# A change to a kernel

A Trainium2 kernel in raw Bass for eight cores. Each change is traced through the code before it is run; then its result is given, and at the end why.

## The inputs

From the reference program:

~~~python
D_MODEL = 1024
BATCH = 8
SEQ = 2048
DEPTH = 2
NORM_EPS = 1e-6
FFN_HALF = 0.5
D_FF = 2816
A_HEAD_DIM = 64
A_WIDTH = D_MODEL // 2
A_HEADS = A_WIDTH // A_HEAD_DIM
W_LORA = 64
A_LORA = 64
G_LORA = 128
GN_EPS = 64e-5
A_PROJ = 3 * A_WIDTH + W_LORA + A_LORA + G_LORA
A_SPLITS = (A_WIDTH, 2 * A_WIDTH, 3 * A_WIDTH, 3 * A_WIDTH + W_LORA,
            3 * A_WIDTH + W_LORA + A_LORA)
B_WIDTH = D_MODEL // 2
B_BLOCKS = 8
B_BLOCK_DIM = B_WIDTH // B_BLOCKS
CONV_WIDTH = 4
LRU_C = 8.0
IN_PROJ = A_PROJ + 2 * B_WIDTH
C_HEAD_DIM = 64
C_HEADS = D_MODEL // C_HEAD_DIM
C_WIDTH = C_HEADS * C_HEAD_DIM
Q_BLOCK = 128
def setup_inputs(seed: int = 0) -> dict:
    key = jax.random.key(seed)
    keys = iter(jax.random.split(key, 64))
    f32 = jnp.float32
    def nrm(shape, scale):
        return scale * jax.random.normal(next(keys), shape, f32)
    def gain(n):
        return 1.0 + nrm((n,), 0.05)
    def ffn_params(prefix, d):
        d[prefix + "_pre_g"] = gain(D_MODEL)
        d[prefix + "_post_g"] = gain(D_MODEL)
        d[prefix + "_w_in"] = nrm((D_MODEL, 2 * D_FF), D_MODEL ** -0.5)
        d[prefix + "_w_out"] = nrm((D_FF, D_MODEL), D_FF ** -0.5)
    d = {"x": nrm((BATCH, SEQ, D_MODEL), 1.0)}
    ffn_params("l0_ffn1", d)
    d["l0_mix_pre_g"] = gain(D_MODEL)
    d["l0_mix_post_g"] = gain(D_MODEL)
    d["l0_w_in"] = nrm((D_MODEL, IN_PROJ), D_MODEL ** -0.5)
    d["l0_mu"] = jax.random.uniform(next(keys), (A_PROJ,), f32, 0.0, 1.0)
    d["l0_w0"] = jnp.linspace(-6.0, -1.0, A_WIDTH, dtype=f32) + nrm((A_WIDTH,), 0.1)
    d["l0_w2"] = nrm((W_LORA, A_WIDTH), 0.1)
    d["l0_a0"] = nrm((A_WIDTH,), 0.1)
    d["l0_a2"] = nrm((A_LORA, A_WIDTH), A_LORA ** -0.5)
    d["l0_g2"] = nrm((G_LORA, A_WIDTH), G_LORA ** -0.5)
    d["l0_k_k"] = 0.85 + nrm((A_WIDTH,), 0.02)
    d["l0_k_a"] = 1.0 + nrm((A_WIDTH,), 0.02)
    d["l0_r_k"] = nrm((A_HEADS, A_HEAD_DIM), 0.1)
    d["l0_lnx_g"] = gain(A_WIDTH)
    d["l0_lnx_b"] = nrm((A_WIDTH,), 0.02)
    d["l0_conv_w"] = nrm((CONV_WIDTH, B_WIDTH), CONV_WIDTH ** -0.5)
    d["l0_conv_b"] = nrm((B_WIDTH,), 0.02)
    d["l0_gate_a_w"] = nrm((B_BLOCKS, B_BLOCK_DIM, B_BLOCK_DIM), B_BLOCK_DIM ** -0.5)
    d["l0_gate_a_b"] = nrm((B_WIDTH,), 0.02)
    d["l0_gate_x_w"] = nrm((B_BLOCKS, B_BLOCK_DIM, B_BLOCK_DIM), B_BLOCK_DIM ** -0.5)
    d["l0_gate_x_b"] = nrm((B_WIDTH,), 0.02)
    a_pow = jax.random.uniform(next(keys), (B_WIDTH,), f32, 0.9, 0.999) ** (1.0 / LRU_C)
    d["l0_lambda"] = jnp.log(a_pow) - jnp.log1p(-a_pow)
    d["l0_w_out"] = nrm((A_WIDTH + B_WIDTH, D_MODEL), (A_WIDTH + B_WIDTH) ** -0.5)
    ffn_params("l0_ffn2", d)
    ffn_params("l1_ffn1", d)
    d["l1_mix_pre_g"] = gain(D_MODEL)
    d["l1_mix_post_g"] = gain(D_MODEL)
    d["l1_w_qkv"] = nrm((D_MODEL, 3 * C_WIDTH), D_MODEL ** -0.5)
    d["l1_w_out"] = nrm((C_WIDTH, D_MODEL), C_WIDTH ** -0.5)
    ffn_params("l1_ffn2", d)
    return d
~~~

## The kernel

This version passes the check below. Parts that the changes do not touch are left out, as marked.

~~~python
import math
from contextlib import ExitStack
import numpy as np
import concourse.bass as bass
import concourse.mybir as mybir
from concourse.bass_utils import run_bass_kernel_spmd
F32 = mybir.dt.float32
BF16 = mybir.dt.bfloat16
AF = mybir.ActivationFunctionType
ALU = mybir.AluOpType
AX = mybir.AxisListType
SEQ = 2048
DM = 1024
DFF = 2816
NJ = 22
NORM_EPS = 1e-6
GN_EPS = 64e-5
NEG_EXP_HALF = -0.6065306597126334
N_CORES = 8
HS = (slice(0, 64), slice(64, 128))
class Sig:
    def __init__(self, name, sem, known):
        self.name, self.sem, self.known = name, sem, known
        self.n, self.at = 0, {}
    def inc(self, key, by=1):
        self.n += by
        self.at[key] = self.n
        return self.sem, by
    def __call__(self, key):
        return self.sem, (1 if self.known is None else self.known[key])
class Sigs:
    def __init__(self, nc, es, known):
        self.nc, self.es, self.known, self.all = nc, es, known, {}
    def __call__(self, name):
        if name not in self.all:
            sem = self.es.enter_context(self.nc.semaphore("s_" + name))
            self.all[name] = Sig(name, sem, None if self.known is None else self.known[name])
        return self.all[name]
class Eng:
    def __init__(self, e):
        self.e, self.past = e, {}
    def wait_ge(self, sem, value):
        if self.past.get(sem.name, 0) < value:
            self.past[sem.name] = value
            self.e.wait_ge(sem, value)
class Background:
    def __init__(self, out):
        self.out, self.q = out, []
    def add(self, chain, period=2):
        self.q.append([chain, period, period])
    def step(self, item):
        for st in item[0]:
            if st is None:
                return
            self.out.append(st)
        self.q.remove(item)
    def tick(self):
        for item in list(self.q):
            item[2] -= 1
            if item[2] <= 0:
                item[2] = item[1]
                self.step(item)
    def drain(self):
        while self.q:
            for item in list(self.q):
                self.step(item)
def ffn_order(k, ffns):
    out = []
    bg = Background(out)
    jobs = [2 * f + b for f in ffns for b in range(2)]
    def pre(ji):
        for sb in range(2):
            n = k.norm("ht", (ji, sb))
            yield ("sq", n, "x", (ji, sb))
            yield None
            yield ("stat", n)
            yield None
            yield ("std", n)
            yield None
            yield ("ht", n, ji, sb, 0)
            yield None
            yield ("ht", n, ji, sb, 1)
    def post(ji):
        for sb in range(2):
            n = k.norm("post", (("f", ji, sb), 7))
            yield ("sq", n, "y", (ji, sb))
            yield None
            yield ("stat", n)
            yield None
            yield ("std", n)
            yield None
            for d2 in range(4):
                if d2 > 0:
                    yield None
                yield ("post", n, ji, sb, d2)
# ... lines 96 to 115 left out
def up_index(ji, g, jj, sb):
    return ((ji * 2 + g) * 11 + jj) * 2 + sb
def down_index(ji, g, dc, sb):
    return ((ji * 2 + g) * 8 + dc) * 2 + sb
def act_square(k, n, src):
    if n >= 2:
        k.act.wait_ge(*k.s("stat")(n - 2))
    k.nc.scalar.activation(out=k.SQ[n % 2][:, :, :], in_=src, func=AF.Square).then_inc(*k.s("sq").inc(n))
def pe_stat(k, n):
    k.pe.wait_ge(*k.s("sq")(n))
    if n >= 2:
        k.pe.wait_ge(*k.s("std")(n - 2))
    for kc in range(8):
        mm = k.nc.tensor.matmul(k.PS[6 + n % 2][:, :], lhsT=k.ones_m[:, :], rhs=k.SQ[n % 2][:, kc, :],
                                start=(kc == 0), stop=(kc == 7))
    mm.then_inc(*k.s("stat").inc(n))
def act_std(k, n):
    k.act.wait_ge(*k.s("stat")(n))
    if n >= 2:
        k.act.wait_ge(*k.s(k.RSTD_USE[n - 2][0])(k.RSTD_USE[n - 2][1]))
    k.nc.scalar.activation(out=k.RSTD[n % 2][:, :], in_=k.PS[6 + n % 2][:, :], func=AF.Ln,
                           bias=k.eps[:, 0:1]).then_inc(*k.s("std").inc(n))
    k.act.wait_ge(*k.s("std")(n))
    k.nc.scalar.activation(out=k.RSTD[n % 2][:, :], in_=k.RSTD[n % 2][:, :], func=AF.Exp,
                           scale=-0.5).then_inc(*k.s("rstd").inc(n))
def pool_ffn(k, order):
    for st in order:
# ... lines 143 to 159 left out
    pe, mm = k.pe, k.nc.tensor.matmul
    for st in order:
# ... lines 162 to 198 left out
    for st in order:
# ... lines 200 to 228 left out
def dve_ffn(k, order):
    dve, nc = k.dve, k.nc
    for st in order:
# ... lines 232 to 263 left out
        elif st[0] == "post":
# ... lines 265 to 269 left out
            dve_post(k, n, k.YT, slice(sb * 512, (sb + 1) * 512), tok, k.GPOST[ji // 2], d2, ("f", ji, sb),
                     k.s("xadd"), (ji, sb, d2))
def dve_post(k, n, yt, cols, tok, gi, d2, key, done, done_key):
    for dc in (2 * d2, 2 * d2 + 1):
        v = k.nc.vector.scalar_tensor_tensor(
            out=yt[:, dc, cols], in0=yt[:, dc, cols], scalar=k.gains[:, gi, dc:dc + 1],
            in1=k.RSTD[n % 2][:, :], op0=ALU.mult, op1=ALU.mult)
        v.then_inc(*k.s("post").inc((key, dc)))
    for dc in (2 * d2, 2 * d2 + 1):
        k.dve.wait_ge(*k.s("post")((key, dc)))
        v = k.nc.vector.tensor_tensor(out=k.XT[:, dc, tok:tok + 512], in0=k.XT[:, dc, tok:tok + 512],
                                      in1=yt[:, dc, cols], op=ALU.add)
    v.then_inc(*done.inc(done_key))
LRU_STEPS = ((("xb0", 0), -0.10), (("xb0", 1), -0.10), (("xb0", 2), -0.10), (("xb0", 3), -0.10),
# ... lines 284 to 303 left out
    for st, tb, c in out:
        if st in ("px", "pg", "lo"):
# ... lines 306 to 312 left out
def sp_spill(k):
    for tb in range(4):
        cols = slice(tb * 512, (tb + 1) * 512)
        for d2 in range(4):
            k.sp.wait_ge(*k.s("xadd")((tb // 2, tb % 2, d2)))
            for kc in (2 * d2, 2 * d2 + 1):
                k.nc.sync.dma_start(out=k.spill[:, kc, cols], in_=k.XT[:, kc, cols]
                                    ).then_inc(*k.s(f"spill{tb}").inc("all", 16))
def sp_lru(k):
    nc = k.nc
    nc.sync.dma_start(out=k.PL, in_=k.D["l0_pl"][:, :].rearrange("p (c n) -> p c n", c=4)).then_inc(*k.s("pl").inc(0, 16))
    nc.sync.dma_start(out=k.PH[:, :, :], in_=k.D["l0_ph"][:, :].rearrange("p (h n) -> p h n", h=4)
                      ).then_inc(*k.s("ph").inc(0, 16))
    nc.sync.dma_start(out=k.MUL[:, :], in_=k.D["l0_mul"][:, :]).then_inc(*k.s("mul").inc(0, 16))
    nc.sync.dma_start(out=k.LNG[:, :, :], in_=k.D["l0_lnx"][:, :].rearrange("p (n c) -> p n c", n=2)
                      ).then_inc(*k.s("lnx").inc(0, 16))
    nc.sync.wait_ge(*k.s("lnx")(0))
# ... lines 330 to 350 left out
    for hp in range(3):
        nc.gpsimd.dma_start(out=k.WH[hp], in_=k.D["l0_w_hp"][hp].rearrange("p (kc n) -> p kc n", kc=8)
                            ).then_inc(*k.s(f"wh{hp}").inc(0, 16))
    for st, tb, c in order:
# ... lines 355 to 372 left out
    pe, mm = k.pe, k.nc.tensor.matmul
    def to_bank(key):
        b, emptied = k.LFILL[key]
        if emptied is not None:
            pe.wait_ge(*k.s(emptied[0])(emptied[1]))
        return k.PS[b]
    for st, tb, c in order:
        tok = slice(tb * 512, (tb + 1) * 512)
        if st == "stat":
            pe_stat(k, c)
        elif st in ("px", "pg"):
# ... lines 384 to 406 left out
def act_lru(k, order):
    act, f, oa, ov = k.act, k.nc.scalar.activation, k.s("oa"), k.s("ov")
    for st, tb, c in order:
        lp, la, lv, lg = (k.s(f"{x}{c % 4}") for x in ("lp", "la", "lv", "lg"))
        t = k.L[c % 4]
        bank = lambda name: k.PS[k.LFILL[(name, tb, c)][0]][:, :]
# ... lines 413 to 457 left out
        elif st == "fin":
            tok = slice(tb * 512, (tb + 1) * 512)
            act.wait_ge(*ov((tb, c, "st")))
            if c == 0:
                f(out=k.TWAL[64:128, tok], in_=k.MXL[0][64:128, :], func=AF.Copy)
                f(out=k.TWAL[0:64, tok], in_=k.MXL[0][0:64, :], func=AF.Tanh).then_inc(*oa.inc((tb, c, "fin")))
            else:
                f(out=k.SGL[:, tok], in_=k.MXL[1], func=AF.Sigmoid).then_inc(*oa.inc((tb, c, "fin")))
        elif st == "a":
            act.wait_ge(*la((tb, "R")))
# ... lines 468 to 472 left out
def dve_lru(k, order):
    dve, v, oa, ov = k.dve, k.nc.vector, k.s("oa"), k.s("ov")
    for st, tb, c in order:
# ... lines 476 to 511 left out
        elif st == "lo":
# ... lines 513 to 518 left out
            v.scalar_tensor_tensor(out=k.MXL[c][:, 0:1], in0=bank[:, 0:1], scalar=om, in1=last, op0=ALU.mult,
                                   op1=ALU.add).then_inc(*ov.inc((tb, c, "c0")))
            v.scalar_tensor_tensor(out=k.MXL[c][:, 1:512], in0=bank[:, 1:512], scalar=om, in1=tm[:, 0:511], op0=ALU.mult,
                                   op1=ALU.add).then_inc(*ov.inc((tb, c, "st")))
            dve.wait_ge(*ov((tb, c, "c0")))
            v.tensor_copy(out=last, in_=tm[:, 511:512]).then_inc(*ov.inc((tb, c, "cl")))
        elif st == "sq":
# ... lines 526 to 544 left out
def dve_const(k):
# ... lines 546 to 554 left out
    v.memset(k.BLK[0:64, 0:64], 1.0)
    v.memset(k.BLK[64:128, 64:128], 1.0).then_inc(*ov.inc("blk"))
    dve.wait_ge(*ov("blk"))
    v.tensor_scalar(out=k.BLKM[:, :], in0=k.BLK[:, :], scalar1=1.0 / 64, scalar2=None, op0=ALU.mult)
    for hp in range(4):
# ... lines 560 to 562 left out
    for hp in range(4):
# ... lines 564 to 572 left out
    bg = Background(out)
    def chain(tb):
        n = k.norm("post", (("o", m, tb), 7))
        yield ("sq", n, tb)
        yield None
        yield ("stat", n)
        yield None
        yield ("std", n)
        yield None
        for d2 in range(4):
            if d2 > 0:
                yield None
            yield ("post", n, tb, d2)
# ... lines 586 to 593 left out
def pe_outproj(k, m, order):
    pe, mm = k.pe, k.nc.tensor.matmul
    for st in order:
        if st[0] == "stat":
            pe_stat(k, st[1])
        elif st[0] == "proj":
# ... lines 600 to 604 left out
            for kc in range(8):
                v = mm(k.PS[4 + i % 2][:, :], lhsT=k.WO[:, kc, dc * 128:(dc + 1) * 128],
                       rhs=k.OT[:, kc, tb * 512:(tb + 1) * 512], start=(kc == 0), stop=(kc == 7))
            v.then_inc(*k.s("oproj").inc(i))
def act_outproj(k, m, order):
    act = k.act
    for st in order:
# ... lines 612 to 617 left out
        elif st[0] == "proj":
            _, tb, dc = st
            i = (m * 4 + tb) * 8 + dc
            act.wait_ge(*k.s("oproj")(i))
            if tb >= 2:
                act.wait_ge(*k.s("oadd")((m, tb - 2, dc // 2)))
            k.nc.scalar.activation(out=k.YTO[tb % 2][:, dc, :], in_=k.PS[4 + i % 2][:, :],
                                   func=AF.Copy).then_inc(*k.s("oy").inc(i))
def dve_outproj(k, m, order):
    for st in order:
        if st[0] == "post":
            _, n, tb, d2 = st
            k.dve.wait_ge(*k.s("rstd")(n))
            if m == 0:
                k.dve.wait_ge(*k.s(f"xback{tb}")("all"))
            dve_post(k, n, k.YTO[tb % 2], slice(0, 512), tb * 512, k.GMIX[m] + 1, d2, ("o", m, tb),
                     k.s("oadd"), (m, tb, d2))
AUNITS = [(g, hp, kt) for g in range(4) for hp in range(8) for kt in range(4 * g + 3, -1, -1)]
AFIRST = {(g, hp): AUNITS.index((g, hp, 4 * g + 3)) for g in range(4) for hp in range(8)}
ALAST = {(g, hp): AUNITS.index((g, hp, 0)) for g in range(4) for hp in range(8)}
def mixer1_order(k):
    out = []
    bg = Background(out)
    def norm(what, g, use):
        k.AN_USE.append(use)
        n = len(k.AN_USE) - 1
        return n, [("asq", n, what, g), None, ("astat", n), None, ("arstd", n, g), None]
    def pre(g):
        n, steps = norm("x", g, ("aht", g))
        yield from steps
        for half in range(2):
            yield ("aht", n, g, half)
            yield None
        for blk in range(4):
            for tp in range(2):
                yield ("pv", g, blk, tp)
                if tp == 1:
                    yield ("ldw", wq_index(g, blk, 0) + 3)
                yield None
            for hp in (2 * blk, 2 * blk + 1):
                yield ("pk", g, hp)
                yield None
                yield ("pq", g, hp)
                yield ("ldw", wq_index(g, blk, 1 + hp % 2) + 3)
                yield None
    def post(g):
        for dc in range(8):
            yield ("oproj", g, dc)
            yield ("ldwo", g * 8 + dc + 3)
            yield None
        n, steps = norm("y", g, ("apost", (g, 7)))
        yield from steps
        for d2 in range(4):
            yield ("apost", n, g, d2)
            yield None
    out.extend([("ldw", 0), ("ldw", 1), ("ldw", 2), ("ldwo", 0), ("ldwo", 1), ("ldwo", 2)])
    def after_first(rest):
        yield from rest
        yield from pre(1)
    first = pre(0)
    while not (out[-1][0] == "ldw" and out[-2] == ("pq", 0, 1)):
        st = next(first)
        if st is not None:
            out.append(st)
    out.extend([("kv", 0, 0), ("kv", 0, 1), ("qk", 0)])
    for i in range(len(AUNITS) + 2):
        if i + 1 < len(AUNITS):
            g, hp, kt = AUNITS[i + 1]
            if hp == 0 and kt == 4 * g + 3:
                bg.drain()
            out.append(("qk", i + 1))
        if i < len(AUNITS):
            g, hp, kt = AUNITS[i]
            if hp == 0 and kt == 4 * g + 3:
                if g < 3:
                    bg.add(pre(g + 1) if g > 0 else after_first(first), 1 if g < 2 else 2)
            out.append(("e", i))
        if i >= 2:
            out.append(("av", i - 2))
            g, hp, kt = AUNITS[i - 2]
            if kt == 0:
                out.append(("otev", g, hp))
                if hp == 7 and g < 3:
                    bg.add(post(g), 1 if g == 0 else 2)
                g2, hp2 = (g, hp + 2) if hp < 6 else (g + 1, hp - 6)
                if g2 < 4:
                    if hp2 < 2 and ("pq", g2, 7) not in out:
                        bg.drain()
# ... lines 706 to 719 left out
    for st in out:
        if st[0] in ("pv", "pk", "pq", "oproj", "astat"):
            k.SHARED_BANK[st] = emptied
            emptied = ("arms", st[1]) if st[0] == "astat" else ("aoprojev" if st[0] == "oproj" else st[0] + "ev", st[1:])
    return out
def wq_index(g, blk, r):
    return g * 12 + 3 * blk + r
def aunit(i):
    g, hp, kt = AUNITS[i]
    d = kt - 4 * g
    return g, hp, kt, d, max(d, 0) * 128
def sp_mixer1(k, order):
    sp, nc = k.sp, k.nc
    for st in order:
        if st[0] == "pk":
            _, g, hp = st
            i = g * 8 + hp
            sp.wait_ge(*k.s("pkev")((g, hp)))
            nc.sync.dma_start(out=k.kdram[hp, :, g * 512:(g + 1) * 512], in_=k.KST[i % 4][:, :]
                              ).then_inc(*k.s(f"kst{i % 4}").inc(i, 16))
        elif st[0] == "pv":
            _, g, blk, tp = st
            i = (g * 4 + blk) * 2 + tp
            sp.wait_ge(*k.s("pvev")((g, blk, tp)))
            for tt in range(2):
                nc.sync.dma_start(out=k.vdram[2 * blk:2 * blk + 2, :, 4 * g + 2 * tp + tt, :].rearrange("h p c -> p h c"),
                                  in_=k.VST[i % 4][:, tt, :].rearrange("p (h c) -> p h c", h=2)
                                  ).then_inc(*k.s(f"vst{i % 4}").inc(i, 16))
        elif st[0] == "kv":
            _, g, hp = st
            slot, j = hp % 2, g * 8 + hp
            if j >= 2:
                sp.wait_ge(*k.s("av")(ALAST[((j - 2) // 8, (j - 2) % 8)]))
            sp.wait_ge(*k.s(f"kst{j % 4}")(j))
            for tp in range(2):
                i = (g * 4 + hp // 2) * 2 + tp
                sp.wait_ge(*k.s(f"vst{i % 4}")(i))
            nc.sync.dma_start(out=k.KB[slot][:, 0:(g + 1) * 512], in_=k.kdram[hp, :, 0:(g + 1) * 512]
                              ).then_inc(*k.s(f"kld{slot}").inc(j, 16))
            nc.sync.dma_start(out=k.VB[slot][:, 0:4 * g + 4, :], in_=k.vdram[hp, :, 0:4 * g + 4, :]
                              ).then_inc(*k.s(f"vld{slot}").inc(j, 16))
def pool_mixer1(k, order):
    pool, nc = k.pool, k.nc
    pool.wait_ge(*k.s("zb")(0))
    nc.gpsimd.affine_select(out=k.NEGM[:, :], in_=k.ZB[:, :], pattern=[[1, 128]], compare_op=ALU.is_gt, fill=-30000.0,
                            base=0, channel_multiplier=-1).then_inc(*k.s("negm").inc(0))
    for st in order:
        if st[0] == "ldw" and st[1] < 48:
            n = st[1]
            (g, b), r = divmod((n - 3) // 3, 4), n % 3
            if n >= 3:
                pool.wait_ge(*(k.s("pv")((g, b, 1)) if r == 0 else k.s("pq")((g, 2 * b + r - 1))))
            b = n // 3 % 4
            src = k.wv_d[b] if r == 0 else k.wqk_d[2 * b + r - 1]
            nc.gpsimd.dma_start(out=k.WQ[n % 3][:, :, :], in_=src.rearrange("p (kc c) -> p kc c", kc=8)
                                ).then_inc(*k.s(f"wq{n % 3}").inc(n, 16))
        elif st[0] == "ldwo" and st[1] < 32:
            n = st[1]
            if n >= 3:
                pool.wait_ge(*k.s("aoproj")(((n - 3) // 8, (n - 3) % 8)))
            nc.gpsimd.dma_start(out=k.WOS[n % 3][:, :, :], in_=k.wo1_d[n % 8].rearrange("p (kc c) -> p kc c", kc=8)
                                ).then_inc(*k.s(f"wos{n % 3}").inc(n, 16))
        elif st[0] == "asq" and st[1] not in (0, 7):
            _, n, what, g = st
            pool.wait_ge(*k.s("astat")(n - 1))
            if what == "y":
                pool.wait_ge(*k.s("aoprojev")((g, 7)))
            src = k.XT[:, :, g * 512:(g + 1) * 512] if what == "x" else k.YT1[:, :, :]
            for kc in range(8):
                v = nc.gpsimd.tensor_tensor(out=k.ASQ[:, kc, :], in0=src[:, kc, :], in1=src[:, kc, :], op=ALU.mult)
            v.then_inc(*k.s("asqp").inc(n))
def pe_mixer1(k, order):
    pe, mm = k.pe, k.nc.tensor.matmul
    bank = k.P8[:, 7, :]
    for st in order:
        kind = st[0]
        if kind in ("pv", "pk", "pq", "oproj", "astat"):
            if k.SHARED_BANK[st] is not None:
                pe.wait_ge(*k.s(k.SHARED_BANK[st][0])(k.SHARED_BANK[st][1]))
        if kind == "astat":
            n = st[1]
            pe.wait_ge(*k.s("asqa" if n in (0, 7) else "asqp")(n))
            for kc in range(8):
                m = mm(bank, lhsT=k.ones_m[:, :], rhs=k.ASQ[:, kc, :], start=(kc == 0), stop=(kc == 7))
            m.then_inc(*k.s("astat").inc(n))
        elif kind == "pv":
            _, g, blk, tp = st
            n = wq_index(g, blk, 0)
            pe.wait_ge(*k.s(f"wq{n % 3}")(n))
            pe.wait_ge(*k.s("aht")(g))
            for tt in range(2):
                tok = (2 * tp + tt) * 128
                for kc in range(8):
                    m = mm(bank[:, tt * 256:(tt + 1) * 256], lhsT=k.HTQ[:, kc, tok:tok + 128], rhs=k.WQ[n % 3][:, kc, :],
                           start=(kc == 0), stop=(kc == 7))
            m.then_inc(*k.s("pv").inc(st[1:]))
        elif kind in ("pk", "pq"):
            _, g, hp = st
            n = wq_index(g, hp // 2, 1 + hp % 2)
            c0 = 0 if kind == "pq" else 128
            pe.wait_ge(*k.s(f"wq{n % 3}")(n))
            for kc in range(8):
                m = mm(bank, lhsT=k.WQ[n % 3][:, kc, c0:c0 + 128], rhs=k.HTQ[:, kc, :], start=(kc == 0), stop=(kc == 7))
            m.then_inc(*k.s(kind).inc(st[1:]))
        elif kind == "oproj":
            _, g, dc = st
            n = g * 8 + dc
            pe.wait_ge(*k.s(f"wos{n % 3}")(n))
            pe.wait_ge(*k.s("otev")((g, 7)))
            for kc in range(8):
                m = mm(bank, lhsT=k.WOS[n % 3][:, kc, :], rhs=k.OTQ[g % 2][:, kc, :], start=(kc == 0), stop=(kc == 7))
            m.then_inc(*k.s("aoproj").inc(st[1:]))
        elif kind == "qk":
            i = st[1]
            g, hp, kt, d, c0 = aunit(i)
            z = 2 * (i % 3)
            pe.wait_ge(*k.s(f"kld{hp % 2}")(g * 8 + hp))
# ... lines 837 to 864 left out
        elif kind == "av":
# ... lines 866 to 869 left out
            if d == 3:
                if j > 0:
                    pe.wait_ge(*k.s("otev")(((j - 1) // 8, (j - 1) % 8)))
                mm(k.P8[:, 6, :], lhsT=k.zeros[:, 0:128], rhs=k.ones_bf[:, :], start=True, stop=True)
            pe.wait_ge(*k.s("att")(i))
            for h in range(2):
                m = mm(k.P8[HS[h], 6, c0:512], lhsT=k.VB[hp % 2][:, kt, HS[h]], rhs=k.ATT[i % 3][:, h, c0:512],
                       start=False, stop=True, skip_group_check=True)
            m.then_inc(*k.s("av").inc(i))
def act_mixer1(k, order):
    act, f = k.act, k.nc.scalar.activation
    for st in order:
        kind = st[0]
        if kind == "asq" and st[1] in (0, 7):
            _, n, what, g = st
            if n > 0:
                act.wait_ge(*k.s("astat")(n - 1))
            if what == "y":
                act.wait_ge(*k.s("aoprojev")((g, 7)))
            f(out=k.ASQ[:, :, :], in_=k.XT[:, :, g * 512:(g + 1) * 512] if what == "x" else k.YT1[:, :, :],
              func=AF.Square).then_inc(*k.s("asqa").inc(n))
        elif kind == "arstd":
            n = st[1]
            act.wait_ge(*k.s("astat")(n))
            if n >= 2:
                act.wait_ge(*k.s(k.AN_USE[n - 2][0])(k.AN_USE[n - 2][1]))
            f(out=k.ARSTD[n % 2][:, :], in_=k.P8[:, 7, :], func=AF.Ln, bias=k.eps[:, 0:1]).then_inc(*k.s("arms").inc(n))
            act.wait_ge(*k.s("arms")(n))
            f(out=k.ARSTD[n % 2][:, :], in_=k.ARSTD[n % 2][:, :], func=AF.Exp, scale=-0.5).then_inc(*k.s("arstd").inc(n))
# ... lines 899 to 924 left out
def sums_later(i):
    g, hp, kt, d, c0 = aunit(i)
    return d != 3 and kt != 0
def dve_mixer1(k, order):
# ... lines 929 to 932 left out
    bank = k.P8[:, 7, :]
    for st in order:
        kind = st[0]
        if kind == "aht":
            _, n, g, half = st
            dve.wait_ge(*k.s("arstd")(n))
            if g > 0:
                dve.wait_ge(*k.s("pq")((g - 1, 7)))
            for kc in range(4 * half, 4 * half + 4):
                m = v.scalar_tensor_tensor(out=k.HTQ[:, kc, :], in0=k.XT[:, kc, g * 512:(g + 1) * 512],
                                           scalar=k.gains[:, k.GMIX[1], kc:kc + 1], in1=k.ARSTD[n % 2][:, :],
                                           op0=ALU.mult, op1=ALU.mult)
            if half == 1:
                m.then_inc(*k.s("aht").inc(g))
        elif kind == "pv":
            _, g, blk, tp = st
            i = (g * 4 + blk) * 2 + tp
            dve.wait_ge(*k.s("pv")(st[1:]))
            if i >= 4:
                dve.wait_ge(*k.s(f"vst{i % 4}")(i - 4))
            v.tensor_copy(out=k.VST[i % 4][:, :, :], in_=bank.rearrange("p (a b) -> p a b", a=2)
                          ).then_inc(*k.s("pvev").inc(st[1:]))
        elif kind == "pk":
            _, g, hp = st
            i = g * 8 + hp
            dve.wait_ge(*k.s("pk")(st[1:]))
            if i >= 4:
                dve.wait_ge(*k.s(f"kst{i % 4}")(i - 4))
            v.tensor_copy(out=k.KST[i % 4][:, :], in_=bank).then_inc(*k.s("pkev").inc(st[1:]))
        elif kind == "pq":
            _, g, hp = st
            dve.wait_ge(*k.s("pq")(st[1:]))
            if g >= 2:
                dve.wait_ge(*k.s("qk")(ALAST[(g - 2, hp)]))
            v.tensor_scalar(out=k.QT[g % 2][:, hp, :], in0=bank, scalar1=0.125, scalar2=None,
                            op0=ALU.mult).then_inc(*k.s("pqev").inc(st[1:]))
        elif kind == "otev":
            _, g, hp = st
            dve.wait_ge(*k.s("av")(ALAST[(g, hp)]))
            if g >= 2:
                dve.wait_ge(*k.s("aoproj")((g - 2, 7)))
            v.tensor_copy(out=k.OTQ[g % 2][:, hp, :], in_=k.P8[:, 6, :]).then_inc(*k.s("otev").inc((g, hp)))
        elif kind == "oproj":
            _, g, dc = st
            dve.wait_ge(*k.s("aoproj")(st[1:]))
            if g > 0:
                dve.wait_ge(*k.s("aadd")((g - 1, dc // 2)))
            v.tensor_copy(out=k.YT1[:, dc, :], in_=bank).then_inc(*k.s("aoprojev").inc(st[1:]))
# ... lines 981 to 992 left out
        elif kind == "acc" and sums_later(st[1]):
# ... lines 994 to 1004 left out
            if d >= 0:
                v.tensor_copy(out=k.ACC[:, :, c0:c1], in_=sp[:, :, c0:c1]).then_inc(*k.s("acc").inc((i, "new")))
            dve.wait_ge(*k.s("acc")((i, "new") if d >= 0 else i))
            dve.wait_ge(*k.s("tri")(i - 1))
            v.tensor_copy(out=k.ACCB[i % 2][:, :, c0:512], in_=k.ACC[:, :, c0:512]).then_inc(*k.s("accb").inc(i))
def home_attn(k, t):
    k.KB = [t("KB", [128, SEQ], BF16) for _ in range(2)]
    k.VB = [t("VB", [128, 16, 128], BF16) for _ in range(2)]
    k.KST = [t("KST", [128, 512], BF16) for _ in range(4)]
    k.VST = [t("VST", [128, 2, 256], BF16) for _ in range(4)]
    k.QT = [t("QT", [128, 8, 512], BF16) for _ in range(2)]
    k.HTQ = t("HTQ", [128, 8, 512], BF16)
    k.OTQ = [t("OTQ", [128, 8, 512], BF16) for _ in range(2)]
    k.WQ = [t("WQ", [128, 8, 256], BF16) for _ in range(3)]
    k.WOS = [t("WOS", [128, 8, 128], BF16) for _ in range(3)]
    k.E = [t("E", [128, 2, 512]) for _ in range(2)]
    k.SP = [t("SP", [128, 2, 512], BF16) for _ in range(4)]
    k.ATT = [t("ATT", [128, 2, 512], BF16) for _ in range(3)]
    k.ACC = t("ACC", [128, 2, 512])
# ... lines 1024 to 1031 left out
PROJ = ("r", "k", "v")
FRONT = ("sa", "pr", "pk", "pv", "kk", "cum", "nrm", "kh", "kn", "til")
MIDDLE = ("tV", "tB", "mN", "mQ", "tK", "s1", "tA", "x1", "s2", "mL", "x2", "s3", "mB", "x3", "s4", "mK", "x4", "s5",
          "r0", "x5")
BACK = ("u0", "m1", "gt", "rm", "c0", "c1", "c2", "c3", "c4", "c5", "c6", "c7", "y", "mean", "bn", "var", "t1", "out")
MASKED = {"mN": ("N", "Bt", "At", "MUS"), "mQ": ("Q", "At", "Bt", "MLS"), "mL": ("LAK", "Kt", "At", "MUS"),
          "mB": ("ARB", "Bt", "Rt", "MUI"), "mK": ("ARK", "Kt", "Rt", "MUI")}
MOVED = {"tV": ("V64", "VT"), "tB": ("B64", "Bt"), "tK": ("K64", "Kt"), "tA": ("A64", "At")}
NU = 16
LAGS = ((0.0, FRONT), (1.2, MIDDLE), (2.35, BACK))
RINGS = {"f": (0, 2), "m": (2, 3), "b": (5, 2)}
H_BANK = 7
CH = [slice(c * 64, (c + 1) * 64) for c in range(8)]
# ... lines 1045 to 1047 left out
        for lag, steps in LAGS:
# ... lines 1049 to 1052 left out
    for st, u in out:
# ... lines 1054 to 1063 left out
    if st in ("pr", "pk", "pv"):
# ... lines 1065 to 1067 left out
    if st in MOVED:
        return [("m", MOVED[st][0], ("ra", (u, MOVED[st][0])))]
    if st in MASKED:
# ... lines 1071 to 1083 left out
def sp_rwkv(k):
    k.sp.wait_ge(*k.s("rv")((NU - 1, "Bt")))
    k.sp.wait_ge(*k.s("rg")((NU - 1, "RK")))
    sp_reload(k, (0, 1, 4, 5))
def sp_reload(k, rows):
    for tb in range(4):
        cols = slice(tb * 512, (tb + 1) * 512)
        for kc in rows:
            k.nc.sync.dma_start(out=k.XT[:, kc, cols], in_=k.spill[:, kc, cols]
                                ).then_inc(*k.s(f"xback{tb}").inc("all", 16))
def pool_rwkv(k, order):
    pool, nc, rg = k.pool, k.nc, k.s("rg")
    tt, ts = nc.gpsimd.tensor_tensor, nc.gpsimd.tensor_scalar
    ra, rv, rp = k.s("ra"), k.s("rv"), k.s("rp")
    F = k.F
    for st, u in order:
        hp, q = u % 4, u // 4
        X = k.X[u % 3]
# ... lines 1102 to 1113 left out
        elif st == "kh":
# ... lines 1115 to 1119 left out
            pool.wait_ge(*rg((u, "KH1")))
            tt(out=F["KH"], in0=F["KH"], in1=F["k"], op=ALU.mult).then_inc(*rg.inc((u, "KH")))
            pool.wait_ge(*ra((u, "EC")))
            if u >= 4:
                pool.wait_ge(*rv((u - 3, "S0")))
            nc.gpsimd.tensor_copy(out=k.ECE[u % 7][:, :], in_=k.ECX[:, :, 64]).then_inc(*rg.inc((u, "ECE")))
        elif st == "kn":
            pool.wait_ge(*rv((u, "KKN")))
            if u > 0:
                pool.wait_ge(*rv((u - 1, "Bt")))
            tt(out=F["BA"], in0=F["KKN"], in1=k.A4[hp], op=ALU.mult).then_inc(*rg.inc((u, "BA")))
        elif st == "til":
            pool.wait_ge(*ra((u, "EN")))
            pool.wait_ge(*rg((u, "KH")))
            if u >= 3:
                pool.wait_ge(*rp((u - 3, "BN")))
                pool.wait_ge(*rv((u - 3, "RT2")))
            tt(out=X["Kt"], in0=F["KH"], in1=F["EN"], op=ALU.mult).then_inc(*rg.inc((u, "Kt")))
            pool.wait_ge(*rv((u, "r")))
            r3, x3 = F["r"].rearrange("p (a b) -> p a b", a=8), X["Rt"].rearrange("p (a b) -> p a b", a=8)
            tt(out=x3, in0=r3, in1=k.ECX[:, :, 1:65], op=ALU.mult).then_inc(*rg.inc((u, "Rt")))
            tt(out=X["RK"], in0=F["r"], in1=F["KH"], op=ALU.mult).then_inc(*rg.inc((u, "RK")))
        elif st == "mN":
            pool.wait_ge(*rv((u, "N")))
            if u >= 2:
                pool.wait_ge(*rp((u - 2, "M1")))
            tt(out=k.M[u % 2]["XA"], in0=k.N["N"], in1=k.ID8[:, :], op=ALU.add).then_inc(*rg.inc((u, "XA")))
        elif st == "t1":
            pool.wait_ge(*ra((u, "rs")))
            if u > 0:
                pool.wait_ge(*rv((u - 1, "t2")))
            tt(out=k.Z["t1"], in0=k.Z["d"], in1=k.Z["RS"], op=ALU.mult).then_inc(*rg.inc((u, "t1")))
def pe_rwkv(k, order):
    pe, mm = k.pe, k.nc.tensor.matmul
    ra, rv, rg, rp = k.s("ra"), k.s("rv"), k.s("rg"), k.s("rp")
    def to_bank(u, name):
        b, emptied = k.FILL[(u, name)]
        if emptied is not None:
            pe.wait_ge(*k.s(emptied[0])(emptied[1]))
        return k.PS[b]
    def products(out, lhs, rhs):
        for c in range(8):
            for hs in HS:
                m = mm(out[hs, CH[c]], lhsT=lhs[hs, CH[c]], rhs=rhs[hs, CH[c]], start=True, stop=True)
        return m
    def gather(out, lhs, rhs, first):
        for c in range(8):
            for hs in HS:
                m = mm(out[hs, CH[c]], lhsT=lhs[hs, CH[c]], rhs=rhs[hs, CH[c]], start=first and c == 0, stop=True,
                       skip_group_check=True)
        return m
    for st, u in order:
        hp, q = u % 4, u // 4
        tok = slice(q * 512, (q + 1) * 512)
        X, M = k.X[u % 3], k.M[u % 2]
        N = k.N
# ... lines 1176 to 1186 left out
        elif st in ("pr", "pk", "pv"):
# ... lines 1188 to 1198 left out
        elif st in MOVED:
# ... lines 1200 to 1206 left out
        elif st in MASKED:
# ... lines 1208 to 1213 left out
        elif st[0] == "s":
            l = int(st[1])
            P, Q = (N["N"], N["Q"]) if l % 2 == 1 else (N["N2"], N["Q2"])
# ... lines 1217 to 1294 left out
def act_rwkv(k, order):
    act, f = k.act, k.nc.scalar.activation
    ra, rv, rg, rp = k.s("ra"), k.s("rv"), k.s("rg"), k.s("rp")
    F, N, Z = k.F, k.N, k.Z
    for st, u in order:
        hp, q = u % 4, u // 4
        X, M = k.X[u % 3], k.M[u % 2]
        bank = lambda name: k.PS[k.FILL[(u, name)][0]][:, :]
# ... lines 1303 to 1311 left out
        elif st in ("pr", "pk", "pv"):
# ... lines 1313 to 1338 left out
        elif st in MOVED:
# ... lines 1340 to 1362 left out
        elif st in ("u0", "m1", "gt"):
# ... lines 1364 to 1385 left out
def dve_rwkv(k, order):
    dve, v = k.dve, k.nc.vector
    ra, rv, rg, rp = k.s("ra"), k.s("rv"), k.s("rg"), k.s("rp")
    F, N, Z = k.F, k.N, k.Z
    b3 = lambda ap: ap.rearrange("p (a b) -> p a b", a=8)
    for st, u in order:
        hp, q = u % 4, u // 4
        X, M = k.X[u % 3], k.M[u % 2]
        bank = lambda name: k.PS[k.FILL[(u, name)][0]][:, :]
        if st in ("pr", "pk", "pv"):
# ... lines 1396 to 1405 left out
            v.scalar_tensor_tensor(out=dst[:, 0:1], in0=bank(n)[:, 0:1], scalar=om, in1=last, op0=ALU.mult,
                                   op1=ALU.add).then_inc(*rv.inc((u, "c0" + n)))
            v.scalar_tensor_tensor(out=dst[:, 1:512], in0=bank(n)[:, 1:512], scalar=om, in1=tm[:, 0:511], op0=ALU.mult,
                                   op1=ALU.add).then_inc(*rv.inc((u, n)))
# ... lines 1410 to 1430 left out
        elif st in MASKED:
# ... lines 1432 to 1488 left out
GAIN_NAMES = ["l0_ffn1_pre_g", "l0_ffn1_post_g", "l0_mix_pre_g", "l0_mix_post_g", "l0_ffn2_pre_g", "l0_ffn2_post_g",
              "l1_ffn1_pre_g", "l1_ffn1_post_g", "l1_mix_pre_g", "l1_mix_post_g", "l1_ffn2_pre_g", "l1_ffn2_post_g"]
HALF_GAINS = [1, 5, 7, 11]
FFN_NAMES = ("l0_ffn1", "l0_ffn2", "l1_ffn1", "l1_ffn2")
class Kernel:
    GPRE = [0, 4, 6, 10]
    GPOST = [1, 5, 7, 11]
    GMIX = [2, 8]
    def __init__(self, es, known):
        self.nc = nc = bass.Bass("TRN2", target_bir_lowering=False)
        self.es, self.s = es, Sigs(nc, es, known)
        self.pe, self.act, self.dve = Eng(nc.tensor), Eng(nc.scalar), Eng(nc.vector)
        self.pool, self.sp = Eng(nc.gpsimd), Eng(nc.sync)
        self.n_barrier = {}
        self.RSTD_USE, self.AN_USE, self.SHARED_BANK = [], [], {}
        self.n_tiles = 0
    def norm(self, signal, key):
        self.RSTD_USE.append((signal, key))
        return len(self.RSTD_USE) - 1
    def barrier(self, eng):
        n = self.n_barrier.get(eng.e, 0)
        self.n_barrier[eng.e] = n + 1
        eng.e.drain().then_inc(self.bar, 1)
        eng.e.wait_ge(self.bar, 5 * (n + 1))
def dram(k):
    nc = k.nc
    def given(name, shape):
        return nc.dram_tensor(name, list(shape), F32, kind="ExternalInput").ap()
# ... lines 1517 to 1525 left out
    k.spill = nc.dram_tensor("xt_spill", [128, 8, SEQ], F32, kind="Internal").ap()
# ... lines 1527 to 1530 left out
    k.kdram = nc.dram_tensor("k_all", [8, 128, SEQ], BF16, kind="Internal").ap()
    k.vdram = nc.dram_tensor("v_all", [8, 128, 16, 128], BF16, kind="Internal").ap()
    k.outT = nc.dram_tensor("outT", [DM, SEQ], F32, kind="ExternalOutput").ap()
def home(k):
    nc = k.nc
    def place(es):
        def tile(name, shape, dt=F32):
            k.n_tiles += 1
            return es.enter_context(nc.sbuf_tensor(f"{name}_{k.n_tiles}", shape, dt))
        return tile
    t = place(k.es)
    k.bar = k.es.enter_context(nc.semaphore("bar"))
    k.XT = t("XT", [128, 8, SEQ])
# ... lines 1544 to 1554 left out
    k.P8 = k.es.enter_context(nc.psum_tensor("ps", [128, 8, 512], F32))
# ... lines 1556 to 1572 left out
    def __init__(self, flat):
        self.flat, self.n = flat, 0
    def f32(self, n):
        self.n += n
        return self.flat[:, self.n - n:self.n]
    def b16(self, n):
        return self.f32(n // 2).bitcast(BF16)
    def norm(self):
        return [self.b16(4096).rearrange("p (a b) -> p a b", a=8) for _ in range(2)], [self.f32(512) for _ in range(2)]
# ... lines 1582 to 1641 left out
def norm_at(k, which):
    k.SQ, k.RSTD = k.norm_home[which]
def sp_program(k, o):
    sp, nc = k.sp, k.nc
# ... lines 1646 to 1649 left out
        for kc in range(8):
# ... lines 1651 to 1783 left out
def build_program():
    _, known = build(None)
    nc, again = build(known)
    assert again == known
    return nc
def _col(v):
    return np.ascontiguousarray(np.asarray(v, np.float32).reshape(8, 128).T)
# ... lines 1791 to 1834 left out
_CACHE = {}
# ... lines 1836 to 1850 left out
~~~

## The check

Each version is built for the chip and then run in the instruction-level simulator with its race detector on. The run must end, and the outputs must be finite and agree with the reference within bounds. A version can fail by a data race, a semaphore race, a deadlock, NaN or inf, wrong values, a read of memory that it has not written, or a refusal by the build. The simulator fills memory that was never written with NaN and refuses most reads of bytes that still belong to an earlier tile. The race detector takes semaphore waits and drains, with what follows from them, as order. Queue order serves between TensorE's matmuls and transposes, except in the row-tile case below; on another engine it does not order a compute instruction's write after an earlier compute instruction's read, whatever the distance. It also counts as data races, when nothing orders them, two engines on one PSUM bank and 32-partition quadrant, reads included; two matmuls from different row tiles of one tiling mode into one bank and quadrant; and two Pool instructions in which different Q7 cores both read or both write the same 16 partitions, the cores being counted from each operand's start partition. A wait on an engine's compute instruction covers its earlier compute instructions. Most reads of SBUF or PSUM bytes last written under another tensor's name are refused, padding included.

## Change 1, to the kernel above

~~~diff
--- before.py
+++ after.py
@@ -642,24 +642,28 @@
         k.AN_USE.append(use)
         n = len(k.AN_USE) - 1
         return n, [("asq", n, what, g), None, ("astat", n), None, ("arstd", n, g), None]
-    def pre(g):
-        n, steps = norm("x", g, ("aht", g))
-        yield from steps
-        for half in range(2):
-            yield ("aht", n, g, half)
-            yield None
+    def pre(gs):
+        for g in gs:
+            n, steps = norm("x", g, ("aht", g))
+            yield from steps
+            for half in range(2):
+                yield ("aht", n, g, half)
+                yield None
         for blk in range(4):
-            for tp in range(2):
-                yield ("pv", g, blk, tp)
-                if tp == 1:
-                    yield ("ldw", wq_index(g, blk, 0) + 3)
-                yield None
+            for g in gs:
+                for tp in range(2):
+                    yield ("pv", g, blk, tp)
+                    if g == gs[-1] and tp == 1:
+                        yield ("ldw", wq_index(g, blk, 0) + 3)
+                    yield None
             for hp in (2 * blk, 2 * blk + 1):
-                yield ("pk", g, hp)
-                yield None
-                yield ("pq", g, hp)
-                yield ("ldw", wq_index(g, blk, 1 + hp % 2) + 3)
-                yield None
+                for g in gs:
+                    yield ("pk", g, hp)
+                    yield None
+                    yield ("pq", g, hp)
+                    if g == gs[-1]:
+                        yield ("ldw", wq_index(g, blk, 1 + hp % 2) + 3)
+                    yield None
     def post(g):
         for dc in range(8):
             yield ("oproj", g, dc)
@@ -671,11 +675,8 @@
             yield ("apost", n, g, d2)
             yield None
     out.extend([("ldw", 0), ("ldw", 1), ("ldw", 2), ("ldwo", 0), ("ldwo", 1), ("ldwo", 2)])
-    def after_first(rest):
-        yield from rest
-        yield from pre(1)
-    first = pre(0)
-    while not (out[-1][0] == "ldw" and out[-2] == ("pq", 0, 1)):
+    first = pre((0, 1))
+    while not (out[-1][0] == "ldw" and out[-2] == ("pq", 1, 1)):
         st = next(first)
         if st is not None:
             out.append(st)
@@ -690,7 +691,7 @@
             g, hp, kt = AUNITS[i]
             if hp == 0 and kt == 4 * g + 3:
                 if g < 3:
-                    bg.add(pre(g + 1) if g > 0 else after_first(first), 1 if g < 2 else 2)
+                    bg.add(pre((g + 1,)) if g > 0 else first, 1 if g < 2 else 2)
             out.append(("e", i))
         if i >= 2:
             out.append(("av", i - 2))
@@ -723,7 +724,11 @@
             emptied = ("arms", st[1]) if st[0] == "astat" else ("aoprojev" if st[0] == "oproj" else st[0] + "ev", st[1:])
     return out
 def wq_index(g, blk, r):
-    return g * 12 + 3 * blk + r
+    return max(g - 1, 0) * 12 + 3 * blk + r
+def kpos(g, hp):
+    return hp * 2 + g if g < 2 else g * 8 + hp
+def vpos(g, blk, tp):
+    return (blk * 2 + g) * 2 + tp if g < 2 else (g * 4 + blk) * 2 + tp
 def aunit(i):
     g, hp, kt = AUNITS[i]
     d = kt - 4 * g
@@ -733,13 +738,13 @@
     for st in order:
         if st[0] == "pk":
             _, g, hp = st
-            i = g * 8 + hp
+            i = kpos(g, hp)
             sp.wait_ge(*k.s("pkev")((g, hp)))
             nc.sync.dma_start(out=k.kdram[hp, :, g * 512:(g + 1) * 512], in_=k.KST[i % 4][:, :]
                               ).then_inc(*k.s(f"kst{i % 4}").inc(i, 16))
         elif st[0] == "pv":
             _, g, blk, tp = st
-            i = (g * 4 + blk) * 2 + tp
+            i = vpos(g, blk, tp)
             sp.wait_ge(*k.s("pvev")((g, blk, tp)))
             for tt in range(2):
                 nc.sync.dma_start(out=k.vdram[2 * blk:2 * blk + 2, :, 4 * g + 2 * tp + tt, :].rearrange("h p c -> p h c"),
@@ -750,9 +755,9 @@
             slot, j = hp % 2, g * 8 + hp
             if j >= 2:
                 sp.wait_ge(*k.s("av")(ALAST[((j - 2) // 8, (j - 2) % 8)]))
-            sp.wait_ge(*k.s(f"kst{j % 4}")(j))
+            sp.wait_ge(*k.s(f"kst{kpos(g, hp) % 4}")(kpos(g, hp)))
             for tp in range(2):
-                i = (g * 4 + hp // 2) * 2 + tp
+                i = vpos(g, hp // 2, tp)
                 sp.wait_ge(*k.s(f"vst{i % 4}")(i))
             nc.sync.dma_start(out=k.KB[slot][:, 0:(g + 1) * 512], in_=k.kdram[hp, :, 0:(g + 1) * 512]
                               ).then_inc(*k.s(f"kld{slot}").inc(j, 16))
@@ -764,9 +769,10 @@
     nc.gpsimd.affine_select(out=k.NEGM[:, :], in_=k.ZB[:, :], pattern=[[1, 128]], compare_op=ALU.is_gt, fill=-30000.0,
                             base=0, channel_multiplier=-1).then_inc(*k.s("negm").inc(0))
     for st in order:
-        if st[0] == "ldw" and st[1] < 48:
+        if st[0] == "ldw" and st[1] < 36:
             n = st[1]
             (g, b), r = divmod((n - 3) // 3, 4), n % 3
+            g += 1
             if n >= 3:
                 pool.wait_ge(*(k.s("pv")((g, b, 1)) if r == 0 else k.s("pq")((g, 2 * b + r - 1))))
             b = n // 3 % 4
@@ -779,7 +785,7 @@
                 pool.wait_ge(*k.s("aoproj")(((n - 3) // 8, (n - 3) % 8)))
             nc.gpsimd.dma_start(out=k.WOS[n % 3][:, :, :], in_=k.wo1_d[n % 8].rearrange("p (kc c) -> p kc c", kc=8)
                                 ).then_inc(*k.s(f"wos{n % 3}").inc(n, 16))
-        elif st[0] == "asq" and st[1] not in (0, 7):
+        elif st[0] == "asq" and st[1] not in (0, 1, 7):
             _, n, what, g = st
             pool.wait_ge(*k.s("astat")(n - 1))
             if what == "y":
@@ -798,7 +804,7 @@
                 pe.wait_ge(*k.s(k.SHARED_BANK[st][0])(k.SHARED_BANK[st][1]))
         if kind == "astat":
             n = st[1]
-            pe.wait_ge(*k.s("asqa" if n in (0, 7) else "asqp")(n))
+            pe.wait_ge(*k.s("asqa" if n in (0, 1, 7) else "asqp")(n))
             for kc in range(8):
                 m = mm(bank, lhsT=k.ones_m[:, :], rhs=k.ASQ[:, kc, :], start=(kc == 0), stop=(kc == 7))
             m.then_inc(*k.s("astat").inc(n))
@@ -810,7 +816,7 @@
             for tt in range(2):
                 tok = (2 * tp + tt) * 128
                 for kc in range(8):
-                    m = mm(bank[:, tt * 256:(tt + 1) * 256], lhsT=k.HTQ[:, kc, tok:tok + 128], rhs=k.WQ[n % 3][:, kc, :],
+                    m = mm(bank[:, tt * 256:(tt + 1) * 256], lhsT=k.HTQ[g % 2][:, kc, tok:tok + 128], rhs=k.WQ[n % 3][:, kc, :],
                            start=(kc == 0), stop=(kc == 7))
             m.then_inc(*k.s("pv").inc(st[1:]))
         elif kind in ("pk", "pq"):
@@ -819,7 +825,7 @@
             c0 = 0 if kind == "pq" else 128
             pe.wait_ge(*k.s(f"wq{n % 3}")(n))
             for kc in range(8):
-                m = mm(bank, lhsT=k.WQ[n % 3][:, kc, c0:c0 + 128], rhs=k.HTQ[:, kc, :], start=(kc == 0), stop=(kc == 7))
+                m = mm(bank, lhsT=k.WQ[n % 3][:, kc, c0:c0 + 128], rhs=k.HTQ[g % 2][:, kc, :], start=(kc == 0), stop=(kc == 7))
             m.then_inc(*k.s(kind).inc(st[1:]))
         elif kind == "oproj":
             _, g, dc = st
@@ -827,7 +833,7 @@
             pe.wait_ge(*k.s(f"wos{n % 3}")(n))
             pe.wait_ge(*k.s("otev")((g, 7)))
             for kc in range(8):
-                m = mm(bank, lhsT=k.WOS[n % 3][:, kc, :], rhs=k.OTQ[g % 2][:, kc, :], start=(kc == 0), stop=(kc == 7))
+                m = mm(bank, lhsT=k.WOS[n % 3][:, kc, :], rhs=k.OTQ[:, kc, :], start=(kc == 0), stop=(kc == 7))
             m.then_inc(*k.s("aoproj").inc(st[1:]))
         elif kind == "qk":
             i = st[1]
@@ -880,7 +886,7 @@
     act, f = k.act, k.nc.scalar.activation
     for st in order:
         kind = st[0]
-        if kind == "asq" and st[1] in (0, 7):
+        if kind == "asq" and st[1] in (0, 1, 7):
             _, n, what, g = st
             if n > 0:
                 act.wait_ge(*k.s("astat")(n - 1))
@@ -936,17 +942,17 @@
         if kind == "aht":
             _, n, g, half = st
             dve.wait_ge(*k.s("arstd")(n))
-            if g > 0:
-                dve.wait_ge(*k.s("pq")((g - 1, 7)))
+            if g > 1:
+                dve.wait_ge(*k.s("pq")((g - 2, 7)))
             for kc in range(4 * half, 4 * half + 4):
-                m = v.scalar_tensor_tensor(out=k.HTQ[:, kc, :], in0=k.XT[:, kc, g * 512:(g + 1) * 512],
+                m = v.scalar_tensor_tensor(out=k.HTQ[g % 2][:, kc, :], in0=k.XT[:, kc, g * 512:(g + 1) * 512],
                                            scalar=k.gains[:, k.GMIX[1], kc:kc + 1], in1=k.ARSTD[n % 2][:, :],
                                            op0=ALU.mult, op1=ALU.mult)
             if half == 1:
                 m.then_inc(*k.s("aht").inc(g))
         elif kind == "pv":
             _, g, blk, tp = st
-            i = (g * 4 + blk) * 2 + tp
+            i = vpos(g, blk, tp)
             dve.wait_ge(*k.s("pv")(st[1:]))
             if i >= 4:
                 dve.wait_ge(*k.s(f"vst{i % 4}")(i - 4))
@@ -954,7 +960,7 @@
                           ).then_inc(*k.s("pvev").inc(st[1:]))
         elif kind == "pk":
             _, g, hp = st
-            i = g * 8 + hp
+            i = kpos(g, hp)
             dve.wait_ge(*k.s("pk")(st[1:]))
             if i >= 4:
                 dve.wait_ge(*k.s(f"kst{i % 4}")(i - 4))
@@ -969,9 +975,9 @@
         elif kind == "otev":
             _, g, hp = st
             dve.wait_ge(*k.s("av")(ALAST[(g, hp)]))
-            if g >= 2:
-                dve.wait_ge(*k.s("aoproj")((g - 2, 7)))
-            v.tensor_copy(out=k.OTQ[g % 2][:, hp, :], in_=k.P8[:, 6, :]).then_inc(*k.s("otev").inc((g, hp)))
+            if g >= 1:
+                dve.wait_ge(*k.s("aoproj")((g - 1, 7)))
+            v.tensor_copy(out=k.OTQ[:, hp, :], in_=k.P8[:, 6, :]).then_inc(*k.s("otev").inc((g, hp)))
         elif kind == "oproj":
             _, g, dc = st
             dve.wait_ge(*k.s("aoproj")(st[1:]))
@@ -1013,8 +1019,8 @@
     k.KST = [t("KST", [128, 512], BF16) for _ in range(4)]
     k.VST = [t("VST", [128, 2, 256], BF16) for _ in range(4)]
     k.QT = [t("QT", [128, 8, 512], BF16) for _ in range(2)]
-    k.HTQ = t("HTQ", [128, 8, 512], BF16)
-    k.OTQ = [t("OTQ", [128, 8, 512], BF16) for _ in range(2)]
+    k.HTQ = [t("HTQ", [128, 8, 512], BF16) for _ in range(2)]
+    k.OTQ = t("OTQ", [128, 8, 512], BF16)
     k.WQ = [t("WQ", [128, 8, 256], BF16) for _ in range(3)]
     k.WOS = [t("WOS", [128, 8, 128], BF16) for _ in range(3)]
     k.E = [t("E", [128, 2, 512]) for _ in range(2)]
~~~

### Trace

1. Hunks in order.
- `pre(gs)`: steps of several groups are interleaved per block; one `ldw` follows the last group.
- `after_first` goes; `first = pre((0, 1))`, and the prelude ends at `("pq", 1, 1)`.
- `bg.add` takes `pre((g + 1,))` or `first`, with the periods kept.
- `wq_index` drops one group; `kpos` and `vpos` are new.
- `sp_mixer1`: KST/VST slots and semaphores `kst*`, `vst*` go by the new positions.
- `pool_mixer1`: limit 36, `g += 1`; Square number 1 leaves Pool.
- `pe_mixer1`: `asqa` for n=1; `HTQ[g % 2]`; single `OTQ`.
- `act_mixer1`: Square n=1 arrives.
- `dve_mixer1`: `aht` waits pq(g-2,7); new slots; `otev` waits aoproj(g-1,7).
- `home_attn`: HTQ two tiles, OTQ one.

2. Weights. Do the loads hit the right slots? `wq_index(0,b,r)` and `wq_index(1,b,r)` are both 3b+r, so loads 0..11 serve both groups. Load 3: (n-3)//3=0 gives (0,0), `g += 1` gives pv(1,0,1), the last reader of slot 0. Load 4 waits pq(1,0). Load 12 gives (1,3), pv(1,3,1); group 2 then reads 12. Load 15 gives pv(2,0,1). The last useful one is 35, and `wq_index(3,3,0)+3` = 36 is skipped. Correct.

3. KST and VST. The issue order for groups 0 and 1 is pk(0,0), pk(1,0), pk(0,1), and `kpos` gives 0,1,2,3 up to 15; group 2 starts at 16. `vpos` gives pv(0,0,*)=0,1, pv(1,0,*)=2,3, then 4; group 2 starts at 16. DVE waits for `kst{i % 4}`(i-4) before it overwrites a slot, so two DMAs on one slot semaphore never overlap.
Does kv(1,hp) see group 0's K? Its own wait is on slot (2hp+1)%4, while group 0 used 2hp%4. SP already waited for kpos(0,hp) in kv(0,hp), which precedes it on the same queue. This closes on that earlier wait, and V likewise.

4. HTQ. aht(2) writes HTQ[0] after pq(0,7), the last TensorE reader of group 0, since pv(0,*) and pk(0,*) stand before it. aht(3) waits pq(1,7). TensorE matmuls complete in program order, as the TensorE page of the Trainium skill states, so one wait covers the earlier reads. pv waits `aht`, and pk and pq follow it.

5. ASQ. n=1 on ACT waits astat(0); astat(1) waits `asqa` of key 1; Pool's n=2 waits astat(1). Keys 0, 1, 7 are counted 1, 2, 3 on one engine. The shared bank is chained by the list itself: astat is emptied by `arms`, the others by their evacuations. ACT reading XT here is the operand form already used for n=0, and bf16 output in SBUF is legal.

6. Space. HTQ grows by 8*512*2 = 8192 bytes per partition and OTQ shrinks by 8192. No net change.

7. OTQ as one tile. `otev` now has `if g >= 1: dve.wait_ge(*k.s("aoproj")((g - 1, 7)))`. The overwrite is guarded. Can that wait be met? All engines follow one list. oproj(g-1,dc) on TensorE waits, through SHARED_BANK, for DVE's evacuation of the previous bank user. So if oproj(g-1,6) and oproj(g-1,7) are both listed after otev(g,0), DVE stops at otev(g,0), the evacuation of oproj(g-1,6) behind it does not run, and TensorE cannot reach oproj(g-1,7). The list position decides.

8. Positions. AUNITS holds 32 units for group 0, 64 for group 1, 96 for group 2. otev of unit u is appended at i=u+2. The tick calls are in left-out lines (706 to 719); how many run per iteration is not printed. With one tick at the end of each iteration:
- post(0) is added at i=33 with period 1: oproj(0,0) at 33, oproj(0,7) at 40; otev(1,0) is for unit 39, at i=41. It fits by one.
- post(1) is added at i=97 with period 2: the first step is at 98, then 100, up to oproj(1,7) at 112. otev(2,0) is for unit 107, at i=109. oproj(1,6) is at 110 and oproj(1,7) at 112, both after it.
- post(2) is added at 193: 194 to 208, with otev(3,0) at 209. It fits.
Does a drain rescue post(1)? The shown `if hp2 < 2 and ("pq", g2, 7) not in out` fires at the latest for otev(1,6), before post(1) is added; at otev(1,7), pq(2,7) is already in `out`. The next shown `bg.drain()` is at the start of group 3's lookahead, i=191. Nothing printed pulls post(1) forward. Previously otev(2,*) waited only for aoproj(0,7), listed long before.

9. The first group. Is pk(0,2) listed before kv(0,2)? After the prelude a None is pending. With one tick per iteration: i=0 nothing, 1 pv(0,1,0), 2 pv(0,1,1), 3 pv(1,1,0), 4 pv(1,1,1), 5 pk(0,2), 6 pq(0,2). `g2, hp2` after otev(0,0) is (0,2), at i=5. If kv is appended there and the tick comes after it, kv(0,2) precedes pk(0,2). SP then waits on `kst{kpos(0,2) % 4}`, value for position 4, whose DMA stands later on SP's own queue, so it never comes. The old stream had pk(0,2) at i=3. The shown drain covers only hp2 < 2. Whether left-out lines top up is not visible.

10. The two-tick case. With two ticks per iteration, post(1) gives one oproj per iteration, 97 to 104, before 109, and pk(0,2) comes near i=2 or 3. Both suspicions would then vanish. Which holds? The drain at `hp2 < 2` had a use in the old code with one tick: 18 remaining steps of pre(0) plus 29 of pre(1), 47 in all, do not fit by i=29. With two ticks they would fit and that drain would be idle. Periods of 1 and 2 also read as counts of iterations. One tick is likelier, though not printed.

11. QT, norms. QT[0] for group 2 waits qk(ALAST(0,hp)), listed earlier. Norm numbers: pre gets 0, 1, 2 before post(0) gets 3, as its eight oproj come first; post(3) stays 7. arstd(3) waits ("aht",1), earlier in the list.

12. Weighing. Data hazards close: the new slots, HTQ and the overwrite of OTQ are guarded. What remains is order in the list: kv(0,2) ahead of pk(0,2) on SP, met first, and otev(2,0) ahead of oproj(1,7) on DVE. Under one tick per iteration both hold every wait for ever. The tick line is left out, so some doubt stays, but a deadlock is the forecast.

Verdict before the run: it deadlocks (chance of passing: 35 in 100).

### Result

The version deadlocked.

~~~text
DeadlockException: Deadlock detected!
simulate(): machine quiescent with 5 timeline(s) still parked — deadlock:
  Core 0: DVE waits for PE, PE waits for DVE.
  Core 0: DVE is stuck at I-4349 (EventSemaphore, just before kernel.py:980): s_aoproj (Sem170) is 14 and must be >= 16. PE I-33614 (Matmult, kernel.py:836) would add 1, but comes 13 instructions after I-33601, where PE is stuck; 17 more instructions would add to it.
  Core 0: PE is stuck at I-33601 (EventSemaphore, just before kernel.py:879): s_otev (Sem168) is 16 and must be >= 17. DVE I-4350 (TensorCopy, kernel.py:980) would add 1, but comes 1 instruction after I-4349, where DVE is stuck; 15 more instructions would add to it.
  Core 0: SP is stuck at I-39357 (EventSemaphore, just before kernel.py:750): s_pvev (Sem151) is 25 and must be >= 26. DVE I-4353 (TensorCopy, kernel.py:959) would add 1, but comes 4 instructions after I-4349, where DVE is stuck; 6 more instructions would add to it.
  Core 0: PL is stuck at I-7046 (EventSemaphore, just before kernel.py:786): s_aoproj (Sem170) is 14 and must be >= 15. PE I-33614 (Matmult, kernel.py:836) would add 1, but comes 13 instructions after I-33601, where PE is stuck; 17 more instructions would add to it.
  Core 0: ACT is stuck at I-10819 (EventSemaphore, just before kernel.py:929): s_tri (Sem160) is 110 and must be >= 111. PE I-33620 (Matmult, kernel.py:868) would add 1, but comes 19 instructions after I-33601, where PE is stuck; 209 more instructions would add to it.
~~~

## Trying a fix

Steps 7 and 8 found it: DVE at line 980 is otev(2,0), wanting s_aoproj 16, aoproj(1,7); PE at 879 wants s_otev 17, that otev, with oproj(1,6) still ahead. Step 9's worry did not occur. A repair with OTQ single can list oproj(1,7) before otev(2,0); post(1) at period 1 does.

~~~diff
--- before.py
+++ after.py
@@ -700,5 +700,5 @@
                 out.append(("otev", g, hp))
                 if hp == 7 and g < 3:
-                    bg.add(post(g), 1 if g == 0 else 2)
+                    bg.add(post(g), 1 if g < 2 else 2)
                 g2, hp2 = (g, hp + 2) if hp < 6 else (g + 1, hp - 6)
                 if g2 < 4:
~~~

With one tick per iteration, which the 13 instructions on PE fit, oproj(1,0) to oproj(1,7) stand at 97 to 104, before otev(2,0) at 109. Square 5 comes at 105, after aht(3) has used norm 4. Group 2 keeps period 2: oproj(2,7) at 208, otev(3,0) at 209, a margin of one. No space or semaphore count changes. The left-out lines and a race not yet reached are the remaining risks, and they look small. Chance of passing: 86 in 100.

The patched version deadlocked.

~~~text
DeadlockException: Deadlock detected!
simulate(): machine quiescent with 5 timeline(s) still parked — deadlock:
  Core 0: PE waits for ACT, ACT waits for PE.
  Core 0: PE is stuck at I-33401 (EventSemaphore, just before kernel.py:836): s_arms (Sem222) is 4 and must be >= 5. ACT I-10725 (Activation, kernel.py:902) would add 1, but comes 8 instructions after I-10717, where ACT is stuck; 3 more instructions would add to it.
  Core 0: ACT is stuck at I-10717 (EventSemaphore, just before kernel.py:929): s_tri (Sem160) is 99 and must be >= 100. PE I-33416 (Matmult, kernel.py:868) would add 1, but comes 15 instructions after I-33401, where PE is stuck; 220 more instructions would add to it.
[cut]
~~~

### A second try, on top of the first

The first wait is gone; the first patch fell short because it ran post(1) at period 1 beside pre(3) at period 2. Both use bank 7. By the trace's tick count, likely but unprinted, pre(3) has asq(4) at 97, astat(4) at 99 and arstd(4) at 101. In tick 99 oproj(1,2) follows astat(4), so SHARED_BANK makes PE wait for arms(4): s_arms is 4 and must be 5. ACT reaches arstd(4) only two iterations later, and first needs s_tri 100, which PE adds 15 instructions after its own stop. The message is cut there. A repair must keep arstd at most one iteration behind astat while post runs. Period 1 for pre(3) does so: astat(4) at 97, arstd(4) at 98, the spacing of pre(2) and post(0), which passed.

~~~diff
--- before.py
+++ after.py
@@ -692,5 +692,5 @@
             if hp == 0 and kt == 4 * g + 3:
                 if g < 3:
-                    bg.add(pre((g + 1,)) if g > 0 else first, 1 if g < 2 else 2)
+                    bg.add(pre((g + 1,)) if g > 0 else first, 1)
             out.append(("e", i))
         if i >= 2:
~~~

PE then waits across one iteration, as at astat(2) 33 and arstd(2) 34, which both runs got past. oproj(1,7) stays at 104, before otev(2,0). Norm 5 has astat at 106 and arstd at 107, with a pv between them, like norm 3 at 42 and 43. pre(3) ends near 124; its QT, HTQ and slot waits name earlier steps. post(2) meets no pre, and ends its oproj at 208. Left-out waits remain the risk. Chance of passing: 86 in 100.

The patched version passed the check.

The run confirms both edits together; the first alone deadlocked, the second alone was not run, and the patched version was not run on a chip. It cures the cycles by list order. It gives up the slower pace of `pre(3)` and `post(1)`. "A repair must keep arstd at most one iteration behind astat" is false: by the same tick count the version before the first patch had 99 and 101, with an `oproj` at 100, and got past them. The tick positions are guesses. `post(2)` at period 1 would widen its margin of one.

## Why change 1 failed

Each engine follows its list, so the step that a wait names must be reachable without passing that wait. Before the change, the second `OTQ` tile protected these lines: `otev` waited for group g - 2, whose `oproj` were listed long before.

The first patch showed a second rule, from `SHARED_BANK`. After an `astat`, the next user of bank 7 waits for `arms`, which ACT supplies at `arstd`. ACT cannot get there if a unit listed in between needs a later TensorE step. A bank user one iteration before `arstd` got past; one two iterations before it did not. With periods 2 and 2, `post(1)` fell on even iterations and `pre(3)` on odd ones, which kept that distance at one.

Both are real semaphore waits that nothing else can meet, so a chip would hang too (not run); the debugging page of the Trainium skill names unsatisfiable waits as a hang cause.

The trace in hindsight. Step 8 decided the first deadlock: six `oproj` by 108 and `otev` (2,0) at 109.

Step 12 is false where it says "kv(0,2) ahead of pk(0,2) on SP, met first". Both failing runs went past it into group 2, and the patched version keeps those lines. Step 9 had rested on left-out lines.

Step 7 names a real edge, "through SHARED_BANK", but not the one met in the first run: PE parked before it, at the `otev` wait before `av`. The same chain, through `arms`, stopped the first patch. Step 5 names that link without placing bank users between `astat` and `arstd`.

Step 3's "two DMAs on one slot semaphore never overlap" is false for `vst`: `for tt in range(2)` issues two per position; the wait for both counts keeps it safe.

Step 10's one tick was a guess, which the counts 14 and pvev 25 support.

To carry over. When a double-buffered tile becomes single, so that a wait moves from group g - 2 to g - 1, place the awaited step and the waiting step by number in the issue list, for each group with its own background period. Before changing a period, place the users of a shared bank against the step that empties it as well.
